# A change to a kernel

A Trainium2 kernel in Tile. Each change is traced through the code before it is run; then its result is given, and at the end why.

## The inputs

From the reference program:

~~~python
D_MODEL = 2048
BATCH = 1
SEQ = 512
DEPTH = 1
CONV_WIDTH = 3
CONV_GROUPS = 8
D_CONV = D_MODEL // 2
HGRN_HEADS = 8
HGRN_DK = 128
HGRN_DV = (D_MODEL // 2) // HGRN_HEADS
D_HGRN_K = HGRN_HEADS * HGRN_DK
D_HGRN_V = HGRN_HEADS * HGRN_DV
CHUNK = 64
D_FF = ((8 * D_MODEL // 3 + 255) // 256) * 256
N_MOD = 6
EPS = 1e-6
SPLITS = (D_CONV, D_CONV, D_CONV, D_HGRN_K, D_HGRN_K, D_HGRN_V, D_HGRN_V, D_MODEL, D_MODEL)
D_IN = sum(SPLITS)
kernel_name = "hybrid_conv_hgrn2_gated_merge_block"
_drawn_inputs = setup_inputs
def setup_inputs(seed: int = 0) -> dict:
    key = jax.random.key(seed)
    ks = jax.random.split(key, 20)
    def nrm(k, shape, fan_in):
        return jax.random.normal(k, shape, jnp.float32) * (fan_in ** -0.5)
    def gain(k, shape):
        return 1.0 + 0.02 * jax.random.normal(k, shape, jnp.float32)
    return {
        "x": jax.random.normal(ks[0], (BATCH, SEQ, D_MODEL), jnp.float32),
        "c": jax.random.normal(ks[1], (BATCH, D_MODEL), jnp.float32),
        "w_ada": nrm(ks[2], (DEPTH, D_MODEL, N_MOD * D_MODEL), D_MODEL) * 0.5,
        "b_ada": 0.02 * jax.random.normal(ks[3], (DEPTH, N_MOD * D_MODEL), jnp.float32),
        "norm_mix_g": gain(ks[4], (DEPTH, D_MODEL)),
        "w_in": nrm(ks[5], (DEPTH, D_MODEL, D_IN), D_MODEL),
        "conv_w": nrm(ks[6], (DEPTH, CONV_WIDTH, D_CONV), CONV_WIDTH),
        "lb_param": jax.random.normal(ks[7], (DEPTH + 1, D_HGRN_K), jnp.float32),
        "gnorm_g": gain(ks[8], (DEPTH, HGRN_DV)),
        "w_conv_out": nrm(ks[9], (DEPTH, D_CONV, D_MODEL), D_CONV),
        "w_hgrn_out": nrm(ks[10], (DEPTH, D_HGRN_V, D_MODEL), D_HGRN_V),
        "w_o": nrm(ks[11], (DEPTH, D_MODEL, D_MODEL), D_MODEL),
        "norm_ffn_g": gain(ks[12], (DEPTH, D_MODEL)),
        "w_ffn_gate": nrm(ks[13], (DEPTH, D_MODEL, D_FF), D_MODEL),
        "w_ffn_up": nrm(ks[14], (DEPTH, D_MODEL, D_FF), D_MODEL),
        "w_ffn_down": nrm(ks[15], (DEPTH, D_FF, D_MODEL), D_FF),
        "norm_final_g": gain(ks[16], (D_MODEL,)),
    }
def setup_inputs(seed=0):
    import zlib
    import numpy as np
    out = dict(_drawn_inputs(seed))
    spreads = {}
    factors = {'norm_mix_g': 7.437,
     'lb_param': 21.726,
     'gnorm_g': 200.0,
     'norm_ffn_g': 64.0,
     'norm_final_g': 24.111}
    for name, (base, spread) in spreads.items():
        noise = np.random.default_rng([zlib.crc32(name.encode()), seed]).standard_normal(out[name].shape)
        drawn = base * np.exp(spread * noise) if base else spread * noise
        out[name] = __import__('jax').numpy.asarray(drawn.astype(out[name].dtype))
    for name, factor in factors.items():
        out[name] = (out[name] * factor).astype(out[name].dtype)
    return out
~~~

## The kernel

This version passes the check below. Parts that the changes do not touch are left out, as marked.

~~~python
from contextlib import ExitStack
import concourse.bass as bass
import concourse.tile as tile
from concourse import mybir
from concourse._compat import with_exitstack
F32 = mybir.dt.float32
F32R = mybir.dt.float32r
U32 = mybir.dt.uint32
AF = mybir.ActivationFunctionType
ALU = mybir.AluOpType
P = 128
T = 512
D = 2048
KC = 16
EPS = 1e-6
LEVELS = (32, 16, 8, 4, 2, 1)
NLV = len(LEVELS) + 1
LOOK = 2
ULOOK = 2
DVE_BUDGET = 2.4
MODS_COST = 1.33
NS = 7
EARLY = 3
TD = 3
RAMP = 6
HCB = 5
COL_C = 0
COL_B = 16
COL_GM = 112
COL_GF = 128
COL_GL = 144
COL_GN = 160
COL_LB = 161
COL_CW = 177
NCOL = 201
GUARD_T = 2.0 ** -32
GUARD_A = 2.0 ** 64 - 2.0 ** 40
GUARD_C = -64.0 * 0.6931471805599453 / GUARD_A
@with_exitstack
def hybrid_block_kernel(ctx: ExitStack, tc: tile.TileContext, xt, cols, wam, war, wst, win, wco, who, wo, wg, wu, wd,
                        cf, out):
    nc = tc.nc
    cnt = [0]
    def nm(s):
        cnt[0] += 1
        return f"{s}{cnt[0]}"
    pp = ctx.enter_context(tc.tile_pool(name="persist", bufs=1, reuse_waits="tile"))
    xpool = ctx.enter_context(tc.tile_pool(name="xact", bufs=8, reuse_waits="tile"))
    s1 = ctx.enter_context(ExitStack())
    r1 = ctx.enter_context(ExitStack())
    cp = r1.enter_context(tc.tile_pool(name="const", bufs=1, side="right", reuse_waits="tile"))
    wmp = r1.enter_context(tc.tile_pool(name="wmod", bufs=2, side="right", reuse_waits="tile"))
    wp = s1.enter_context(tc.tile_pool(name="wts", bufs=3, reuse_waits="tile"))
    bpool = s1.enter_context(tc.tile_pool(name="actb", bufs=5, reuse_waits="tile"))
    opool = r1.enter_context(tc.tile_pool(name="acto", bufs=8, side="right", reuse_waits="tile"))
    hpool = s1.enter_context(tc.tile_pool(name="acth", bufs=16, reuse_waits="tile"))
    pools = {"x": xpool, "b": bpool, "o": opool, "h": hpool}
    def psum_pools(stack, *kinds):
        return [stack.enter_context(tc.tile_pool(name=f"{k}ps{nm('')}", bufs=n, space=bass.MemoryType.PSUM, reuse_waits="tile"))
                for k, n in kinds]
    ps1 = ctx.enter_context(ExitStack())
    psp = {}
    psp["mm"], psp["aux"] = psum_pools(ps1, ("mm", 3), ("aux", 2))
    def act(dt=F32, shape=(P, 2, T), g="b"):
        return pools[g].tile(list(shape), dt, tag="act" + g, name=nm(g))
    def aux(shape=(P, T)):
        return psp["aux"].tile(list(shape), F32, tag="aux", name=nm("x"))
    def mmt(shape=(P, 2, T)):
        return psp["mm"].tile(list(shape), F32, tag="mm", name=nm("m"))
    V, S, G, TE = nc.vector, nc.scalar, nc.gpsimd, nc.tensor
    cfs = cp.tile([P, 640 + 64 * NLV], F32, name="cfs")
    ones = pp.tile([P, P], F32, name="ones")
    col = pp.tile([P, NCOL], F32, name="col")
    nc.sync.dma_start(col, cols)
    nc.sync.dma_start(ones, cf[:, 0:128])
    nc.sync.dma_start(cfs, cf[:, 128:768 + 64 * NLV])
    ident = cfs[:, 0:128]
    rmask = cfs[:, 128:640]
    cms = cfs[:, 640:640 + 64 * NLV].bitcast(U32).rearrange("p (l j) -> p l j", j=64)
    csil = cp.tile([P, KC], F32, name="csil")
    modc = pp.tile([P, 96], F32, name="modc")
    lbc = cp.tile([P, 64], F32, name="lbc")
    smat = cp.tile([P, 2, 4, P], F32, name="smat")
    epsc = pp.tile([P, 1], F32, name="epsc")
    rt = pp.tile([P, T], F32, name="rt")
    accs = pp.tile([P, T], F32, name="accs")
    rowt = rt
    G.memset(epsc, EPS)
    def flat(t):
        return t.rearrange("p a b -> p (a b)")
    wlist = []
    wstate = {"dma": 0, "prep": 0, "use": 0, "raw": {}, "hl": {}}
    def w_dma():
        i = wstate["dma"]
        if i >= len(wlist):
            return
        raw = wp.tile([P, 1024], F32, tag="raw", name=nm("wr"))
        nw = wlist[i].shape[-1]
        nc.sync.dma_start(raw[:, 0:nw], wlist[i])
        wstate["raw"][i] = raw
        wstate["dma"] = i + 1
    def w_prep():
        i = wstate["prep"]
        if i >= len(wlist):
            return
        while wstate["dma"] <= i:
            w_dma()
        raw = wstate["raw"].pop(i)
        hi = wp.tile([P, 4, 256], F32R, tag="hi", name=nm("wh"))
        lo = wp.tile([P, 4, 256], F32R, tag="lo", name=nm("wl"))
        nw = wlist[i].shape[-1]
        S.copy(flat(hi)[:, 0:nw], raw[:, 0:nw])
        V.tensor_tensor(flat(lo)[:, 0:nw], raw[:, 0:nw], flat(hi)[:, 0:nw].bitcast(F32), op=ALU.subtract)
        wstate["hl"][i] = (hi, lo)
        wstate["prep"] = i + 1
    def next_w(look=LOOK):
        i = wstate["use"]
        while wstate["prep"] <= min(i + look, len(wlist) - 1):
            w_prep()
        while wstate["dma"] <= min(i + look + 1, len(wlist) - 1):
            w_dma()
        wstate["use"] = i + 1
        return wstate["hl"].pop(i)
    background = []
    slow = {"gen": None, "rate": 0.0, "credit": 0.0}
    def slow_step(used=0.0, k=None):
        slow["credit"] = min(max(slow["credit"] + slow["rate"] - used, -6.0), 6.0)
        while slow["gen"] is not None and (slow["credit"] >= MODS_COST or k == "all"):
            slow["credit"] -= MODS_COST
            try:
                next(slow["gen"])
            except StopIteration:
                slow["gen"] = None
    def bg(n=1):
        used = 0.0
        for _ in range(n):
            while background:
                try:
                    used += next(background[0]) or 0.0
                    break
                except StopIteration:
                    background.pop(0)
        slow_step(used)
    def drain():
        while background:
            bg()
    def split(src, g="b"):
        hi, lo = act(F32R, g=g), act(F32R, g=g)
        S.copy(flat(hi), flat(src))
        V.tensor_tensor(flat(lo), flat(src), flat(hi).bitcast(F32), op=ALU.subtract)
        return hi, lo
    def kslice(pairs, kc):
        hi, lo = pairs[kc // 2]
        return hi[:, kc % 2, :], lo[:, kc % 2, :]
    ALL = slice(0, T)
    HALF = (slice(0, T // 2), slice(T // 2, T))
    def mm3(ps, w, kc, n, a, first, last, tok=ALL):
        hi, lo = w
        ah, al = a[0][:, tok], a[1][:, tok]
        wh = hi[:, kc, n * P:(n + 1) * P]
        wl = lo[:, kc, n * P:(n + 1) * P]
        TE.matmul(ps, wh, ah, start=first, stop=False)
        TE.matmul(ps, wh, al, start=False, stop=False)
        TE.matmul(ps, wl, ah, start=False, stop=last)
    def proj(pairs, nkq, k0=0, nbg=1):
        ps = mmt()
        for kq in range(nkq):
            w = next_w()
            for kc in range(4):
                a = kslice(pairs, k0 + kq * 4 + kc)
                for n in range(2):
                    mm3(ps[:, n, :], w, kc, n, a, kq == 0 and kc == 0, kq == nkq - 1 and kc == 3)
            bg(nbg)
        return ps
    def proj_tok(pairs, tok, hook):
        ps = mmt()
        for kq in range(4):
            w = next_w()
            for kc in range(4):
                a = kslice(pairs, kq * 4 + kc)
                for n in range(2):
                    mm3(ps[:, n, tok], w, kc, n, a, kq == 0 and kc == 0, kq == 3 and kc == 3, tok)
            hook()
        return ps
    def rstd(ps, n, t, tok=ALL):
        S.activation(t[:, tok], ps, AF.Sqrt, bias=epsc, scale=1.0 / n)
        V.reciprocal(t[:, tok], t[:, tok])
        return t
    def bc2(a):
        return a.unsqueeze(1).to_broadcast([P, 2, T])
    def winblk(j):
        return [win[j, kq] for kq in range(4)]
    panels = [[24], [20, 4, 8], [24, 20, 4, 8], [24, 20, 4, 8], [24, 20, 4, 8]]
    for n in range(KC):
        g = n // 4
        wlist.append(wst[n][:, 0:512 if g else 768])
        if g and n % 4 < len(panels[g]):
            wlist.append(win[panels[g][n % 4], g - 1])
    wlist.extend(win[b, 3] for b in panels[4])
    wlist.extend(winblk(0))
    for hp in range(4):
        if hp:
            wlist.extend(winblk(12 + hp) + winblk(16 + hp) + winblk(24 + hp) + winblk(20 + hp))
        if hp < 3:
            wlist.extend(winblk(5 + hp) + winblk(9 + hp) + winblk(1 + hp))
    for j in range(8):
        wlist.extend(winblk(36 + j))
    for j in range(8):
        wlist.extend([who[j, kq] for kq in range(2)])
    for j in range(8):
        wlist.extend(winblk(28 + j) + [wco[j, kq] for kq in range(2)])
    for j in (0, 1, 2, 3, 4, 5, 6, 7, 6, 7):
        wlist.extend([wo[j, kq] for kq in range(4)])
    S.activation(csil, col[:, COL_C:COL_C + KC], AF.Silu)
    c32 = act()
# ... lines 216 to 219 left out
    for j in range(8):
# ... lines 221 to 223 left out
        S.activation(flat(sq), flat(xp), AF.Square)
        if accx is None:
            accx = sq
        else:
            V.tensor_tensor(flat(accx), flat(accx), flat(sq), op=ALU.add)
        xn.append(xp)
    ms = aux()
    for n in range(2):
        TE.matmul(ms, ones, accx[:, n, :], start=(n == 0), stop=(n == 1))
    rs = rstd(ms, D, rt)
    def mods_mm(n):
        aps = aux()
        for kq in range(4):
            wt = act(g="o")
            nc.sync.dma_start(flat(wt), wam[n, kq])
            wv = flat(wt).rearrange("p (k n) -> p k n", k=4)
            for k in range(4):
                TE.matmul(aps[32 * k:32 * k + 32, 0:256], c32v[:, kq * 4 + k, :], wv[:, k, :],
                          start=(kq == 0), stop=(kq == 3), skip_group_check=True)
        arow = smat[:, n % 2, 0:2, :].rearrange("p a b -> p (a b)")
        S.copy(arow, aps[:, 0:256])
        return arow
    def mods_h(n, arow):
        tps = aux()
        for i in range(2):
            TE.transpose(tps[:, i * P:(i + 1) * P], arow[:, i * P:(i + 1) * P], ident)
        scol = cp.tile([P, 6], F32, name=nm("scol"), tag="scol", bufs=3)
        V.tensor_reduce(scol[:, 0:2], tps[:, 0:256].rearrange("p (i q r) -> p i q r", q=4, r=32)[:, :, :, 0],
# ... lines 252 to 256 left out
        if e == 0:
            V.tensor_tensor(xn[j], xn[j], bc2(rs), op=ALU.mult)
            h.append((act(F32R, g="h"), act(F32R, g="h")))
        hh, hl = h[j]
        V.tensor_scalar(xn[j][:, e, :], xn[j][:, e, :], scol[:, 3:4], scol[:, 4:5], op0=ALU.mult, op1=ALU.add)
# ... lines 262 to 265 left out
    def v_block(ps, w, kq, first, last):
        hi, lo = w
        for kc in range(4):
            ah, al = kslice(h, kq * 4 + kc)
            f, l = first and kc == 0, last and kc == 3
            for t in range(4):
                ts_ = slice(t * P, (t + 1) * P)
                TE.matmul(ps[:, t, :], ah[:, ts_], hi[:, kc, :], start=f and t % 2 == 0, stop=False, skip_group_check=True)
                TE.matmul(ps[:, t, :], al[:, ts_], hi[:, kc, :], start=False, stop=False, skip_group_check=True)
                TE.matmul(ps[:, t, :], ah[:, ts_], lo[:, kc, :], start=False, stop=l, skip_group_check=True)
    def part_add(b, ps):
        if b not in part:
            part[b] = act(F32, (P, 4, 256) if b == 20 else (P, 2, T))
            S.copy(flat(part[b]), flat(ps))
        else:
            V.tensor_tensor(flat(part[b]), flat(part[b]), flat(ps), op=ALU.add)
    def panel(b, kq):
        w = next_w(1)
        if b == 20:
            ps = mmt((P, 4, 256))
            v_block(ps, w, kq, True, True)
        else:
            ps = mmt()
            for kc in range(4):
                a = kslice(h, kq * 4 + kc)
                for m in range(2):
                    mm3(ps[:, m, :], w, kc, m, a, kc == 0, kc == 3)
        part_add(b, ps)
# ... lines 294 to 322 left out
    def vproj():
        ps = mmt((P, 4, 256))
        for kq in range(4):
            v_block(ps, next_w(), kq, kq == 0, kq == 3)
            bg()
        return ps
    def evac_qfg(hp, pq, pf, pg):
        E = act(g="x")
        S.activation(flat(E), flat(pf), AF.Exp, scale=-1.0)
        q = act(g="x")
        S.activation(flat(q), flat(pq), AF.Silu)
        sg = act(g="x")
        S.activation(flat(sg), flat(pg), AF.Silu)
        return q, E, sg
    def evac_v(ps):
        v = act(F32, (P, 4, 256), g="x")
        S.copy(flat(v), flat(ps))
        return v
    o_t = []
    def late(a, lv):
        if lv == NLV - 1:
            return a
        m = LEVELS[lv]
        if len(a.shape) == 2:
            return a.rearrange("p (b j) -> p b j", j=2 * m)[:, :, m:2 * m]
        return a.rearrange("p c (b j) -> p c b j", j=2 * m)[:, :, :, m:2 * m]
    def core(hp, q, E, sg, v):
# ... lines 350 to 367 left out
        L = act(g="x")
# ... lines 369 to 371 left out
        for li in range(0, NLV, 2):
            xs = []
            for lv in range(li, min(li + 2, NLV)):
# ... lines 375 to 379 left out
                X = act()
# ... lines 381 to 389 left out
                V.tensor_tensor(Xv[:, :, m:2 * m], Xv[:, :, m:2 * m], qv[:, :, m:2 * m], op=ALU.mult)
                xs.append((X, X))
                yield 2.4
            for e in range(2):
                sp = aux((P, 2, 4, 64))
                for i, (xa, xb) in enumerate(xs):
                    for c in range(8):
                        pr = 64 * (c % 2)
                        tt = slice(c * 64, c * 64 + 64)
                        TE.matmul(late(sp[pr:pr + 64, i, c // 2, :], li + i), xa[:, e, tt], late(xb[:, e, tt], li + i),
                                  start=True, stop=True, skip_group_check=True)
                for i in range(len(xs)):
                    for pr in (0, 64):
                        mk = late(cms[pr:pr + 64, li + i, :], li + i)
# ... lines 404 to 407 left out
        EA = act(g="x")
        S.activation(flat(EA), flat(L), AF.Exp)
        EB = act(g="x")
# ... lines 411 to 414 left out
        gl = cp.tile([P, 24], F32, name=nm("gl"), tag="gl", bufs=2)
# ... lines 416 to 423 left out
        for e in range(2):
            sp = aux((P, 4, 64))
            for c in range(4):
                TE.matmul(sp[0:64, c, :], EB[:, e, c * 128:c * 128 + 64], EA[:, e, c * 128 + 64:c * 128 + 128],
                          start=True, stop=True, skip_group_check=True)
            S.copy(smat[0:64, e, :, 64:128], sp[0:64, :, :])
        yield 0.3
# ... lines 431 to 436 left out
        for e in range(2):
            tp = aux((P, 3, P))
            for c in range(3):
                TE.transpose(tp[:, c, :], EB[:, e, c * P:(c + 1) * P], ident)
            S.copy(kT[:, e, :, :], tp)
        yield 0.2
        for e in range(2):
            kvp = aux((P, 3, P))
            for c in range(3):
                TE.matmul(kvp[:, c, :], kT[:, e, c, :], v[:, c, e * P:(e + 1) * P], start=True, stop=True)
            V.tensor_copy(st[:, e, 0, :], kvp[:, 0, :])
            for c in (1, 2):
# ... lines 449 to 452 left out
        for e in range(2):
            op = aux((P, 4, P))
            for c in range(4):
                TE.matmul(op[:, c, :], v[:, c, e * P:(e + 1) * P], smat[:, e, c, :], start=True, stop=(c == 0))
                if c:
                    TE.matmul(op[:, c, :], st[:, e, c - 1, :], EA[:, e, c * P:(c + 1) * P], start=False, stop=True)
            V.tensor_copy(ot[:, e, :], op.rearrange("p c j -> p (c j)"))
            yield 0.6
# ... lines 461 to 463 left out
        for e in range(2):
            mp = aux()
            TE.matmul(mp, ones, sq[:, e, :], start=True, stop=True)
            r = rstd(mp, P, rr[:, e, :])
            V.scalar_tensor_tensor(ot[:, e, :], ot[:, e, :], col[:, COL_GN:COL_GN + 1], r, op0=ALU.mult, op1=ALU.mult)
# ... lines 469 to 472 left out
    u_dram = [nc.dram_tensor(f"u_scratch_{j}", (P, 2, T), F32).ap() for j in range(4)]
# ... lines 474 to 493 left out
    def mods():
        for md in range(4):
            for b in range(4):
                acc = act(F32, (P, T))
                for s in range(8):
                    wt = wmp.tile([P, 2, T], F32, tag="wm", name=nm("wm"))
# ... lines 500 to 507 left out
                    yield
                rp = aux()
                TE.matmul(rp[32 * b:32 * b + 32, :], ones[:, 0:32], acc, start=True, stop=True)
                S.copy(rowt[32 * b:32 * b + 32, :], rp[32 * b:32 * b + 32, :])
            tp = aux((P, 4, P))
            for j in range(4):
                TE.transpose(tp[:, j, :], rowt[:, j * P:(j + 1) * P], ident)
            c0 = 32 + 16 * md
            V.tensor_tensor(modc[:, c0:c0 + 16].rearrange("p (b j) -> p b j", j=4),
# ... lines 517 to 522 left out
    for hp in range(4):
        o_t.append(None)
        if hp:
            pq = proj(h, 4)
# ... lines 527 to 532 left out
        drain()
        background.append(core(hp, *qeg, v))
        if hp == 0:
            conv(0)
# ... lines 537 to 539 left out
    for j in range(8):
        ps = proj(h, 4, nbg=2)
        m = act(g="x")
        S.activation(flat(m), flat(ps), AF.Sigmoid)
        m_t.append(m)
    for j in range(8):
        ps = proj(o_t, 2)
        V.tensor_tensor(flat(m_t[j]), flat(m_t[j]), flat(ps), op=ALU.mult)
    u = []
    for j in range(4):
        y = act()
        nc.sync.dma_start(y, u_dram[j])
        u.append(split(y, "o"))
    mg = [None] * 8
    for j in range(8):
        ps = proj(h, 4)
        sa = act()
        S.activation(flat(sa), flat(ps), AF.Sigmoid)
        if j == 7:
            for i in range(7):
                mg[i] = split(m_t[i], "h")
        ps = proj(u, 2)
        V.tensor_tensor(flat(sa), flat(sa), flat(ps), op=ALU.mult)
        V.tensor_tensor(flat(m_t[j]), flat(m_t[j]), flat(sa), op=ALU.add)
        if j == 7:
            mg[j] = split(m_t[j], "h")
    def evac_x1(j, ps, gcol, tok, sqa=None, last=7):
        xp = x1[j]
        for e in range(2):
            n = gcol + 2 * j + e
            V.scalar_tensor_tensor(xp[:, e, tok], ps[:, e, tok], modc[:, n:n + 1], xp[:, e, tok], op0=ALU.mult, op1=ALU.add)
        if sqa is None:
            return None
        sq = sqa()
        S.activation(sq[:, :, tok], xp[:, :, tok], AF.Square)
        if j == 0:
            V.tensor_tensor(accs[:, tok], sq[:, 0, tok], sq[:, 1, tok], op=ALU.add)
        elif j < last:
            for e in range(2):
                V.tensor_tensor(accs[:, tok], accs[:, tok], sq[:, e, tok], op=ALU.add)
        return sq
    def stats_begin(m, tok):
        TE.matmul(m, ones, accs[:, tok], start=True, stop=False)
        return m
    def stats_fin(m, sqs, tok):
        for i, sq in enumerate(sqs):
            for n in range(2):
                TE.matmul(m, ones, sq[:, n, tok], start=False, stop=(n == 1 and i == len(sqs) - 1))
        return rstd(m, D, rt, tok)
    slow_step(k="all")
    r1.close()
    H = T // 2
    r2 = ctx.enter_context(ExitStack())
    wr2 = r2.enter_context(tc.tile_pool(name="wraw2", bufs=3, side="right", reuse_waits="tile"))
    r3 = ctx.enter_context(ExitStack())
    sap = r3.enter_context(tc.tile_pool(name="sacta", bufs=16, side="right", reuse_waits="tile"))
    ulist = []
    def upass(t, hpair, kinds):
        ulist.extend((t[hpair, kq], u, kinds[2 * kq + u]) for kq in range(4) for u in range(2))
    CLK = "C" * 8
    STK = "S" * NS + "C" * (8 - NS)
    passes = [(t, p) for p in range(22) for t in (wg, wu)]
    for half in range(2):
        for t, p in passes[:EARLY]:
            if (t, p) != (wu, 0):
                upass(t, p, CLK)
            elif half == 0:
                upass(t, p, "H" * 8)
    for i, (t, p) in enumerate(passes[EARLY:]):
        upass(t, p, "S" * RAMP + "C" * (8 - RAMP) if i == 0 else STK)
        if t is wg and p % 2 == 0 and p:
            ulist.extend((wd[j, p // 2 - 1], u, "D") for j in range(8) for u in range(2))
    ulist.extend((wd[j, 10], u, "D" if 2 * j + u < TD else "T") for j in range(8) for u in range(2))
    kept = []
    us = {"dma": 0, "prep": 0, "use": 0, "raw": {}, "hl": {}, "pool": None, "after": ()}
    def u_dma():
        i = us["dma"]
        src = ulist[i][0]
        raw = wr2.tile([P, 2, 4, P], F32, tag="raw", name=nm("ur"))
        nc.sync.dma_start(raw, src.rearrange("p (u b n) -> p u b n", u=2, b=4))
        us["raw"][i] = us["raw"][i + 1] = raw
        us["dma"] = i + 2
    sa = [[sap.tile([P, 2, H], F32R, tag="sa", name=nm("sa")) for _ in range(2)] for _ in range(8)]
    sb = []
    pend = []
    def pstep():
        while pend:
            try:
                next(pend[0])
                return
            except StopIteration:
                pend.pop(0)
    def pdrain():
        while pend:
            pstep()
    def a21(j):
        k = 2 * (NS - 1 - j)
        t = sb[NS - 1 - k // 8][k // 4 % 2]
        return t[:, 1 + k % 4, :], t[:, 2 + k % 4, :]
    def aop(j, e, half):
        if half == 0:
            t, i = sa[j], e
        elif j >= NS:
            t, i = sb[j], e
        elif e == 0:
            return a21(j)
        else:
            t, i = sb[j], 0
        return t[0][:, i, :], t[1][:, i, :]
    def h2_direct(j, half, temp):
        tok = HALF[half]
        y = temp()
        V.tensor_tensor(y[:, :, tok], x1[j][:, :, tok], rt[:, tok].unsqueeze(1).to_broadcast([P, 2, H]), op=ALU.mult)
        for e in range(2):
            n = 2 * j + e
            if j % 2 and half == 1:
                V.tensor_scalar(y[:, e, tok], y[:, e, tok], modc[:, 64 + n:65 + n], modc[:, 48 + n:49 + n],
                                op0=ALU.mult, op1=ALU.add)
            else:
                S.activation(y[:, e, tok], y[:, e, tok], AF.Identity, bias=modc[:, 48 + n:49 + n],
                             scale=modc[:, 64 + n:65 + n])
        if half == 0 or j >= NS:
            hi, lo = (sa if half == 0 else sb)[j]
            S.copy(hi, y[:, :, tok])
            V.tensor_tensor(lo, y[:, :, tok], hi.bitcast(F32), op=ALU.subtract)
        else:
            for e in range(2):
                hi, lo = aop(j, e, 1)
                S.copy(hi, y[:, e, tok])
                V.tensor_tensor(lo, y[:, e, tok], hi.bitcast(F32), op=ALU.subtract)
    def stats_a(sq):
        yield
        stats_fin(stats_begin(aux()[:, HALF[0]], HALF[0]), (sq,), HALF[0])
        for j in range(8):
            h2_direct(j, 0, act)
            yield
    x1 = []
    for j in range(8):
        xp = act(g="x")
        nc.sync.dma_start(xp, xt[j])
        x1.append(xp)
        if j < 6:
            evac_x1(j, proj(mg, 4), 32, ALL, act)
    for i, tok in enumerate(HALF):
        for j in (6, 7):
            ps = proj_tok(mg, tok, pstep)
            if j == 7 and i == 1:
                break
            sq = evac_x1(j, ps, 32, tok, act)
        if i == 0:
            pend.append(stats_a(sq))
            for _ in range(3):
                u_dma()
    psB = ps
    pdrain()
    s1.close()
    s2 = ctx.enter_context(ExitStack())
    wp2 = s2.enter_context(tc.tile_pool(name="wts2", bufs=3, reuse_waits="tile"))
    hcp = s2.enter_context(tc.tile_pool(name="hc", bufs=HCB, reuse_waits="tile"))
    tmp = s2.enter_context(tc.tile_pool(name="evt", bufs=2, reuse_waits="tile"))
    s2s = s2.enter_context(ExitStack())
    sbp = s2s.enter_context(tc.tile_pool(name="sactb", bufs=2 * NS, reuse_waits="tile"))
    clp = s2s.enter_context(tc.tile_pool(name="sactc", bufs=2 * (8 - NS), reuse_waits="tile")) if NS < 8 else None
    for j in range(8):
        sb.append([sbp.tile([P, 5, H], F32R, tag="sb", name=nm("sb")) if j < NS else
                   clp.tile([P, 2, H], F32R, tag="sc", name=nm("sc")) for _ in range(2)])
    def hc(dt=F32, shape=(P, 2, T)):
        return hcp.tile(list(shape), dt, tag="hc", name=nm("hc"))
    def u_prep():
        i = us["prep"]
        while us["dma"] <= i:
            u_dma()
        _, u, kind = ulist[i]
        raw = us["raw"].pop(i)[:, u, :, :]
        pool = us["pool"] if kind == "T" else wp2
        shp = [P, 4, P] if kind == "T" else [P, 7, P]
        if kind == "H":
            k = len(kept)
            t = sb[k // 2][k % 2]
            hi, lo = (t[:, 1 + 2 * b:3 + 2 * b, :].rearrange("p a (c n) -> p (a c) n", n=P) for b in range(2))
            kept.append((hi, lo))
        else:
            hi = pool.tile(shp, F32R, tag="hi", name=nm("uh"))
            lo = pool.tile(shp, F32R, tag="lo", name=nm("ul"))
        if kind == "S":
            S.copy(hi[:, 0:3, :], raw[:, 1:4, :])
            sm = wp2.tile([P, 4, P], F32, tag="sm", name=nm("us"), bufs=2)
            V.tensor_tensor(sm[:, 0:2, :], raw[:, 1:3, :], raw[:, 0:1, :].to_broadcast([P, 2, P]), op=ALU.subtract)
            V.tensor_tensor(sm[:, 2, :], sm[:, 1, :], raw[:, 1, :], op=ALU.add)
            V.tensor_tensor(sm[:, 3, :], raw[:, 3, :], sm[:, 2, :], op=ALU.subtract)
            S.copy(hi[:, 3:7, :], sm)
            V.tensor_tensor(lo[:, 0:3, :], raw[:, 1:4, :], hi[:, 0:3, :].bitcast(F32), op=ALU.subtract)
            V.tensor_tensor(lo[:, 3:7, :], sm, hi[:, 3:7, :].bitcast(F32), op=ALU.subtract)
        else:
            with ExitStack() as order:
                for ins in us["after"] if i >= len(ulist) - 12 else ():
                    order.enter_context(tc.issue_after(ins.ins))
                S.copy(hi[:, 0:4, :], raw)
                V.tensor_tensor(lo[:, 0:4, :], raw, hi[:, 0:4, :].bitcast(F32), op=ALU.subtract)
        us["hl"][i] = (hi, lo)
        us["prep"] = i + 1
    def u_ahead(n=ULOOK):
        i = us["use"]
        for k in range(i, min(i + n + 1, len(ulist))):
            if ulist[k][2] == "T" and us["pool"] is None:
                break
            if us["prep"] <= k:
                u_prep()
        while us["dma"] <= min(i + n + 3, len(ulist) - 2):
            u_dma()
    def next_u():
        i = us["use"]
        u_ahead()
        us["use"] = i + 1
        return us["hl"].pop(i)
    def m3(ps, wh, wl, ah, al, first, last):
        TE.matmul(ps, wh, ah, start=first, stop=False, skip_group_check=True)
        TE.matmul(ps, wh, al, start=False, stop=False, skip_group_check=True)
        return TE.matmul(ps, wl, ah, start=False, stop=last, skip_group_check=True)
    def h2_sums(j):
        y = hc(F32, (P, 4, H))
        hi, lo = aop(j, 0, 1)
# ... lines 762 to 773 left out
    def cl_unit(w, j, half, o0, o1, first, last):
        hi, lo = w
        for e in range(2):
            ah, al = aop(j, e, half)
            for o, b in ((o0, 1 + 2 * e), (o1, 2 * e)):
                m3(o, hi[:, b, :], lo[:, b, :], ah, al, first and e == 0, last and e == 1)
    def cl_pass(half, ws=None):
        ps = mmt()
        for j in range(8):
            if ws is None:
                w = next_u()
            else:
                u_ahead(min(j, ULOOK - 1))
                w = ws[j]
            cl_unit(w, j, half, ps[:, 0, HALF[half]], ps[:, 1, HALF[half]], j == 0, j == 7)
            pstep()
        return ps
    PROD = ((0, 0, 0), (1, 1, 2), (2, 4, 5), (3, 5, 4), (4, 2, 6), (5, 3, 3), (6, 6, 1))
    def st_pass(ns=NS):
        ps = psp["st"].tile([P, 8, H], F32, tag="st", name=nm("st"))
        for j in range(8):
            w = next_u()
            if j < ns:
                hi, lo = w
                for o, a_, b_ in PROD:
                    t, i = (sa[j], a_) if a_ < 2 else (sb[j], a_ - 2)
                    m3(ps[:, o, :], hi[:, b_, :], lo[:, b_, :], t[0][:, i, :], t[1][:, i, :],
                       j == 0 and o % 2 == 0, j == 7)
            else:
                cl_unit(w, j, 0, ps[:, 1, :], ps[:, 6, :], False, j == 7)
                cl_unit(w, j, 1, ps[:, 4, :], ps[:, 7, :], False, j == 7)
            pstep()
        pdrain()
        return ps
    def st_evac(ps, c):
        m1 = tmp.tile([P, H], F32, tag="m1", name=nm("e"))
        u3 = tmp.tile([P, H], F32, tag="u3", name=nm("e"))
# ... lines 811 to 818 left out
        V.tensor_tensor(c[:, 1, 0:H], ps[:, 6, :], c[:, 1, 0:H], op=ALU.add)
        if NS < 8:
            V.tensor_tensor(c[:, 1, H:T], ps[:, 7, :], c[:, 1, H:T], op=ALU.add)
        yield
    hid = {}
    def gate_evac(p, ps, c):
        yield from st_evac(ps, c)
        S.activation(flat(c), flat(c), AF.Silu)
        yield
    def up_evac(p, ps, cg):
        c = hc()
        yield from st_evac(ps, c)
        V.tensor_tensor(flat(c), flat(c), flat(cg), op=ALU.mult)
        yield
        yield from hid_split(p, c)
    def hid_split(p, c):
        hi, lo = hc(F32R), hc(F32R)
        S.copy(flat(hi), flat(c))
        yield
        V.tensor_tensor(flat(lo), flat(c), flat(hi).bitcast(F32), op=ALU.subtract)
        hid[p] = (hi, lo)
        yield
    def down(hd, ps):
        for u in range(2):
            hi, lo = next_u()
            hv = hi.rearrange("p a b -> p (a b)")[:, 0:512].rearrange("p (k n) -> p k n", k=2)
            lv = lo.rearrange("p a b -> p (a b)")[:, 0:512].rearrange("p (k n) -> p k n", k=2)
            for k in range(2):
                for n in range(2):
                    ns = slice(n * P, (n + 1) * P)
                    m3(ps[:, n, :], hv[:, k, ns], lv[:, k, ns], hd[u][0][:, k, :], hd[u][1][:, k, :],
                       u == 0 and k == 0, u == 1 and k == 1)
            pstep()
    def ev_x1(j, ps):
        evac_x1(j, ps, 80, ALL)
        yield
    def stats_b():
        sqB = evac_x1(7, psB, 32, HALF[1], hc)
        stats_fin(stats_begin(aux()[:, HALF[1]], HALF[1]), (sqB,), HALF[1])
        yield
        for j in range(8):
            h2_direct(j, 1, hc)
            yield
            yield
    def sums(js):
        for j in js:
            yield from h2_sums(j)
            yield
    pend.append(stats_b())
    cgs = {}
    for half in range(2):
        tok = HALF[half]
        psu = None
        if half == 1:
            psu = cl_pass(1, kept)
        for t, p in passes[:EARLY]:
            if t is wg:
                ps = cl_pass(half)
                if half == 0:
                    cgs[p] = hc()
                S.activation(cgs[p][:, :, tok], ps[:, :, tok], AF.Silu)
            if p == 0 and (t is wg) == (half == 1):
                ps = psu if half == 1 else cl_pass(0)
                V.tensor_tensor(cgs[p][:, :, tok], cgs[p][:, :, tok], ps[:, :, tok], op=ALU.mult)
                if half == 1:
                    pend.append(hid_split(p, cgs.pop(p)))
        pdrain()
        if half == 0:
            pend.append(sums(range(NS - 2)))
    pend.append(sums(range(NS - 2, min(RAMP, NS))))
    ps1.close()
    ps2 = ctx.enter_context(ExitStack())
    psp["st"] = ps2.enter_context(tc.tile_pool(name="stps", bufs=2, space=bass.MemoryType.PSUM, reuse_waits="tile"))
    for i, (t, p) in enumerate(passes[EARLY:]):
        ps = st_pass(NS if i else RAMP)
        if i == 0:
            pend.append(sums(range(min(RAMP, NS), NS)))
        if t is wg:
            cgs[p] = hc()
            pend.append(gate_evac(p, ps, cgs[p]))
        else:
            if p < 21:
                pend.append(up_evac(p, ps, cgs.pop(p)))
        if t is wg and p % 2 == 0 and p:
            hd = [hid.pop(p - 2), hid.pop(p - 1)]
            for j in range(8):
                if j % 2 == 0:
                    dps = psp["st"].tile([P, 4, T], F32, tag="st", name=nm("st"))
                pj = dps[:, 2 * (j % 2):2 * (j % 2) + 2, :]
                down(hd, pj)
                pend.append(ev_x1(j, pj))
            pdrain()
    s2s.close()
    r3.close()
    us["pool"] = ctx.enter_context(tc.tile_pool(name="tailw", bufs=16, reuse_waits="tile"))
    obp = ctx.enter_context(tc.tile_pool(name="tailo", bufs=3, reuse_waits="tile"))
    def up_last(p, ps, cg):
        c = hc()
        hi, lo = hc(F32R), obp.tile([P, 2, T], F32R, tag="lo", name=nm("lo"), bufs=1)
        hid[p] = (hi, lo)
        def fin(tok):
            V.tensor_tensor(c[:, :, tok], c[:, :, tok], cg[:, :, tok], op=ALU.mult)
            return (S.copy(hi[:, :, tok], c[:, :, tok]),
                    V.tensor_tensor(lo[:, :, tok], c[:, :, tok], hi[:, :, tok].bitcast(F32), op=ALU.subtract))
        m1 = tmp.tile([P, H], F32, tag="m1", name=nm("e"))
        u3 = tmp.tile([P, H], F32, tag="u3", name=nm("e"))
        S.copy(m1, ps[:, 0, :])
        V.tensor_tensor(c[:, :, 0:H], ps[:, 1:3, :], m1.unsqueeze(1).to_broadcast([P, 2, H]), op=ALU.add)
        V.tensor_tensor(u3, ps[:, 3, :], c[:, 1, 0:H], op=ALU.add)
        V.tensor_tensor(c[:, 1, 0:H], ps[:, 5, :], c[:, 1, 0:H], op=ALU.add)
        V.tensor_tensor(c[:, 1, 0:H], ps[:, 6, :], c[:, 1, 0:H], op=ALU.add)
        us["after"] = fin(HALF[0])
        with ExitStack() as order:
            for ins in us["after"]:
                order.enter_context(tc.issue_after(ins.ins))
            V.tensor_tensor(c[:, :, H:T], ps[:, 4:6, :], u3.unsqueeze(1).to_broadcast([P, 2, H]), op=ALU.add)
            if NS < 8:
                V.tensor_tensor(c[:, 1, H:T], ps[:, 7, :], c[:, 1, H:T], op=ALU.add)
            fin(HALF[1])
    up_last(21, ps, cgs.pop(21))
    hd = [hid.pop(20), hid.pop(21)]
    def sq_t():
        return obp.tile([P, 2, T], F32, tag="sq", name=nm("sq"))
    def out_half(j):
        return obp.tile([P, 2, H], F32, tag="ob", name=nm("ob"), bufs=14)
    ws = []
    def tail_w(j, u):
        while len(ws) <= 2 * j + u:
            ws.append(next_u())
        return ws[2 * j + u]
    def tail_mm(ps, j, u, tok, fresh=True, to=None):
        hi, lo = tail_w(j, u)
        hv = hi[:, 0:4, :].rearrange("p a b -> p (a b)").rearrange("p (k n) -> p k n", k=2)
        lv = lo[:, 0:4, :].rearrange("p a b -> p (a b)").rearrange("p (k n) -> p k n", k=2)
        for k in range(2):
            for n in range(2):
                ns = slice(n * P, (n + 1) * P)
                ins = m3(ps[:, n, to or tok], hv[:, k, ns], lv[:, k, ns], hd[u][0][:, k, tok], hd[u][1][:, k, tok],
                         fresh and u == 0 and k == 0, u == 1 and k == 1)
        return ins
    st = psp["st"].tile([P, 4, T], F32, tag="st", name=nm("st"))
    for u in range(2):
        for j in range(4):
            tail_mm(st[:, 2 * (j % 2):2 * (j % 2) + 2, :], j, u, HALF[0], j < 2, HALF[j // 2])
    ps2.close()
    psp["aux"], psp["mm"] = psum_pools(ctx, ("aux", 2), ("mm", 3))
    def tail_stats(sqs, tok):
        stats_fin(stats_begin(aux()[:, tok], tok), sqs, tok)
    def emit_out(j, ob, tok):
        V.tensor_tensor(ob, ob, rt[:, tok].unsqueeze(1).to_broadcast([P, 2, H]), op=ALU.mult)
        nc.sync.dma_start(out[j][:, :, tok], ob)
    done = None
    for tok in HALF:
        outs = []
        for j in range(8):
            if tok is HALF[0] and j < 4:
                ps = st[:, 2 * (j % 2):2 * (j % 2) + 2, HALF[j // 2]]
            else:
                ps = mmt()
                for u in range(2):
                    ins = tail_mm(ps, j, u, tok)
            if j == 1 and done is not None:
                with tc.issue_after(ins.ins):
                    tail_stats(*done)
            sqs = (sqs if j == 7 else ()) + (evac_x1(j, ps, 80, tok, sq_t, 6),)
            ob = out_half(j)
            outs.append(ob)
            for e in range(2):
                n = 2 * j + e
                S.activation(ob[:, e, :], x1[j][:, e, tok], AF.Copy, scale=col[:, COL_GL + n:COL_GL + n + 1])
            if done is not None:
                for k in {2: (0, 1), 3: (2, 3), 4: (4, 5), 5: (6, 7)}.get(j, ()):
                    emit_out(k, done_outs[k], HALF[0])
        done, done_outs = (sqs, tok), outs
    tail_stats(*done)
    for j in range(8):
        emit_out(j, outs[j], HALF[1])
def _layout(inputs):
    import numpy as np
    def colm(v):
        return np.asarray(v).reshape(-1, P).T
    def wtile(w, n=256, k=4):
        K, N = w.shape
        r = w.reshape(K // (P * k), k, P, N // n, n).transpose(3, 0, 2, 1, 4)
        return np.ascontiguousarray(r).reshape(N // n, K // (P * k), P, k * n)
# ... lines 1004 to 1022 left out
    for nm_, w in (("wg", g["w_ffn_gate"][0]), ("wu", g["w_ffn_up"][0])):
        r = w.reshape(4, 2, 2, P, 22, 2, P)
        q = np.empty((22, 4, P, 2, 4, P), np.float32)
        for b, (e, n) in enumerate(((0, 1), (0, 0), (1, 1), (1, 0))):
            q[:, :, :, :, b, :] = r[:, :, e, :, :, n, :].transpose(3, 0, 2, 1, 4)
        a[nm_] = q.reshape(22, 4, P, 1024)
    a["wd"] = wtile(g["w_ffn_down"][0])
    cf = np.zeros((P, 768 + 64 * NLV), np.float32)
    cf[:, 0:128] = 1.0
# ... lines 1032 to 1034 left out
    t = np.arange(64)[None]
    for i, m in enumerate(LEVELS):
        cf[:, 768 + 64 * i:832 + 64 * i] = (s // (2 * m) == t // (2 * m)) & (s % (2 * m) < m) & (t % (2 * m) >= m)
    cf[:, 768 + 64 * (NLV - 1):] = s == t
    a["cf"] = cf
    return a
def kernel(**inputs):
# ... lines 1042 to 1045 left out
    from concourse.bass_utils import run_bass_kernel_spmd as _run
    nc = _bacc.Bacc("TRN2", target_bir_lowering=False, num_devices=1)
    arrays, args = {}, []
    for name, a in _layout(inputs).items():
        a = _np.ascontiguousarray(a)
        arrays[f"in_{name}_dram"] = a
        args.append(nc.dram_tensor(f"in_{name}_dram", a.shape, _mybir.dt.from_np(a.dtype), kind="ExternalInput").ap())
    args.append(nc.dram_tensor("out_0_dram", (8, P, 2, T), F32, kind="ExternalOutput").ap())
# ... lines 1054 to 1059 left out
~~~

## The check

Each version is built for the chip and then run in the instruction-level simulator with its race detector on. The run must end, and the outputs must be finite and agree with the reference within bounds. A version can fail by a data race, a semaphore race, a deadlock, NaN or inf, wrong values, a read of memory that it has not written, or a refusal by the build. The simulator fills memory that was never written with NaN and refuses most reads of bytes that still belong to an earlier tile. Tile gives a tile its slot at its first write; tiles of one tag take their slots in the order in which the code first writes them, while other ready work may be reordered; a deadlock over slots is found when the kernel is built. The race detector takes semaphore waits and drains, with what follows from them, as order. Queue order serves between TensorE's matmuls and transposes, except in the row-tile case below; on another engine it does not order a compute instruction's write after an earlier compute instruction's read, whatever the distance. It also counts as data races, when nothing orders them, two engines on one PSUM bank and 32-partition quadrant, reads included; two matmuls from different row tiles of one tiling mode into one bank and quadrant; and two Pool instructions in which different Q7 cores both read or both write the same 16 partitions, the cores being counted from each operand's start partition. A wait on an engine's compute instruction covers its earlier compute instructions. Most reads of SBUF or PSUM bytes last written under another tensor's name are refused, padding included.

## Change 1, to the kernel above

~~~diff
--- before.py
+++ after.py
@@ -19,10 +19,10 @@
 ULOOK = 2
 DVE_BUDGET = 2.4
 MODS_COST = 1.33
-NS = 7
+NS = 8
 EARLY = 3
-TD = 3
-RAMP = 6
+TU = 2
+RAMP = 8
 HCB = 5
 COL_C = 0
 COL_B = 16
@@ -54,6 +54,8 @@
     bpool = s1.enter_context(tc.tile_pool(name="actb", bufs=5, reuse_waits="tile"))
     opool = r1.enter_context(tc.tile_pool(name="acto", bufs=8, side="right", reuse_waits="tile"))
     hpool = s1.enter_context(tc.tile_pool(name="acth", bufs=16, reuse_waits="tile"))
+    sump = s1.enter_context(tc.tile_pool(name="sums", bufs=1, reuse_waits="tile"))
+    sums_ = {"t": sump.tile([P, T], F32, name="accs")}
     pools = {"x": xpool, "b": bpool, "o": opool, "h": hpool}
     def psum_pools(stack, *kinds):
         return [stack.enter_context(tc.tile_pool(name=f"{k}ps{nm('')}", bufs=n, space=bass.MemoryType.PSUM, reuse_waits="tile"))
@@ -83,7 +85,6 @@
     smat = cp.tile([P, 2, 4, P], F32, name="smat")
     epsc = pp.tile([P, 1], F32, name="epsc")
     rt = pp.tile([P, T], F32, name="rt")
-    accs = pp.tile([P, T], F32, name="accs")
     rowt = rt
     G.memset(epsc, EPS)
     def flat(t):
@@ -571,6 +572,7 @@
         if sqa is None:
             return None
         sq = sqa()
+        accs = sums_["t"]
         S.activation(sq[:, :, tok], xp[:, :, tok], AF.Square)
         if j == 0:
             V.tensor_tensor(accs[:, tok], sq[:, 0, tok], sq[:, 1, tok], op=ALU.add)
@@ -579,7 +581,7 @@
                 V.tensor_tensor(accs[:, tok], accs[:, tok], sq[:, e, tok], op=ALU.add)
         return sq
     def stats_begin(m, tok):
-        TE.matmul(m, ones, accs[:, tok], start=True, stop=False)
+        TE.matmul(m, ones, sums_["t"][:, tok], start=True, stop=False)
         return m
     def stats_fin(m, sqs, tok):
         for i, sq in enumerate(sqs):
@@ -609,15 +611,21 @@
         upass(t, p, "S" * RAMP + "C" * (8 - RAMP) if i == 0 else STK)
         if t is wg and p % 2 == 0 and p:
             ulist.extend((wd[j, p // 2 - 1], u, "D") for j in range(8) for u in range(2))
-    ulist.extend((wd[j, 10], u, "D" if 2 * j + u < TD else "T") for j in range(8) for u in range(2))
+    tail0 = len(ulist)
+    torder = [(j, 0) for j in range(TU)] + [(j, 1) for j in range(TU)] + [(j, u) for j in range(TU, 8) for u in range(2)]
+    ulist.extend((wd[j, 10], u, "D" if i < TU else "T") for i, (j, u) in enumerate(torder))
     kept = []
     us = {"dma": 0, "prep": 0, "use": 0, "raw": {}, "hl": {}, "pool": None, "after": ()}
     def u_dma():
         i = us["dma"]
-        src = ulist[i][0]
+        src = ulist[i][0] if i < tail0 else wd[(i - tail0) // 2, 10]
         raw = wr2.tile([P, 2, 4, P], F32, tag="raw", name=nm("ur"))
         nc.sync.dma_start(raw, src.rearrange("p (u b n) -> p u b n", u=2, b=4))
-        us["raw"][i] = us["raw"][i + 1] = raw
+        if i < tail0:
+            us["raw"][i] = us["raw"][i + 1] = raw
+        else:
+            for u in range(2):
+                us["raw"][tail0 + torder.index(((i - tail0) // 2, u))] = raw
         us["dma"] = i + 2
     sa = [[sap.tile([P, 2, H], F32R, tag="sa", name=nm("sa")) for _ in range(2)] for _ in range(8)]
     sb = []
@@ -692,11 +700,12 @@
                 u_dma()
     psB = ps
     pdrain()
+    msB = stats_begin(aux()[:, HALF[1]], HALF[1])
     s1.close()
     s2 = ctx.enter_context(ExitStack())
     wp2 = s2.enter_context(tc.tile_pool(name="wts2", bufs=3, reuse_waits="tile"))
     hcp = s2.enter_context(tc.tile_pool(name="hc", bufs=HCB, reuse_waits="tile"))
-    tmp = s2.enter_context(tc.tile_pool(name="evt", bufs=2, reuse_waits="tile"))
+    tmp = s2.enter_context(tc.tile_pool(name="evt", bufs=1, reuse_waits="tile"))
     s2s = s2.enter_context(ExitStack())
     sbp = s2s.enter_context(tc.tile_pool(name="sactb", bufs=2 * NS, reuse_waits="tile"))
     clp = s2s.enter_context(tc.tile_pool(name="sactc", bufs=2 * (8 - NS), reuse_waits="tile")) if NS < 8 else None
@@ -707,7 +716,7 @@
         return hcp.tile(list(shape), dt, tag="hc", name=nm("hc"))
     def u_prep():
         i = us["prep"]
-        while us["dma"] <= i:
+        while i not in us["raw"]:
             u_dma()
         _, u, kind = ulist[i]
         raw = us["raw"].pop(i)[:, u, :, :]
@@ -854,7 +863,7 @@
         yield
     def stats_b():
         sqB = evac_x1(7, psB, 32, HALF[1], hc)
-        stats_fin(stats_begin(aux()[:, HALF[1]], HALF[1]), (sqB,), HALF[1])
+        stats_fin(msB, (sqB,), HALF[1])
         yield
         for j in range(8):
             h2_direct(j, 1, hc)
@@ -935,17 +944,18 @@
             if NS < 8:
                 V.tensor_tensor(c[:, 1, H:T], ps[:, 7, :], c[:, 1, H:T], op=ALU.add)
             fin(HALF[1])
+    sums_["t"] = obp.tile([P, T], F32, tag="accs", name="accs2", bufs=1)
     up_last(21, ps, cgs.pop(21))
     hd = [hid.pop(20), hid.pop(21)]
     def sq_t():
         return obp.tile([P, 2, T], F32, tag="sq", name=nm("sq"))
     def out_half(j):
         return obp.tile([P, 2, H], F32, tag="ob", name=nm("ob"), bufs=14)
-    ws = []
+    ws = {}
     def tail_w(j, u):
-        while len(ws) <= 2 * j + u:
-            ws.append(next_u())
-        return ws[2 * j + u]
+        while (j, u) not in ws:
+            ws[torder[len(ws)]] = next_u()
+        return ws[j, u]
     def tail_mm(ps, j, u, tok, fresh=True, to=None):
         hi, lo = tail_w(j, u)
         hv = hi[:, 0:4, :].rearrange("p a b -> p (a b)").rearrange("p (k n) -> p k n", k=2)
@@ -958,7 +968,7 @@
         return ins
     st = psp["st"].tile([P, 4, T], F32, tag="st", name=nm("st"))
     for u in range(2):
-        for j in range(4):
+        for j in range(TU):
             tail_mm(st[:, 2 * (j % 2):2 * (j % 2) + 2, :], j, u, HALF[0], j < 2, HALF[j // 2])
     ps2.close()
     psp["aux"], psp["mm"] = psum_pools(ctx, ("aux", 2), ("mm", 3))
@@ -971,7 +981,7 @@
     for tok in HALF:
         outs = []
         for j in range(8):
-            if tok is HALF[0] and j < 4:
+            if tok is HALF[0] and j < TU:
                 ps = st[:, 2 * (j % 2):2 * (j % 2) + 2, HALF[j // 2]]
             else:
                 ps = mmt()
~~~

### Trace

1. Hunks in order.
 - Constants: `NS` 7→8, `RAMP` 6→8, and `TU = 2` replaces `TD = 3`.
 - `accs` leaves `persist` for a one-slot pool `sums` inside `s1`, reached through `sums_["t"]`.
 - `evac_x1` and `stats_begin` read `sums_["t"]`.
 - The tail of `ulist` follows `torder`, and `u_dma` maps each raw tile to two positions of it.
 - `stats_begin` for half 1 moves before `s1.close()` as `msB`, and `stats_b` finishes it.
 - `evt` goes from 2 slots to 1.
 - `u_prep` loops on `i not in us["raw"]`.
 - A new `accs2` sits in `tailo`, `ws` becomes a dict, and the early tail in `st` covers j < 2.

2. Space in the middle stage, bytes per partition.
 - persist is 512 + 832 + 384 + 32 + 2048 = 3808, with small tiles rounded to 32.
 - xact 32768, wraw2 12288, sacta 16·2048 = 32768.
 - wts2 is 3·3584·2 + 2·2048 = 25600.
 - hc 20480, evt 2048, sactb 16·5120 = 81920.
 - The sum is 211680. The Trainium skill's SBUF page leaves about 208 KiB, so about 1,100 bytes remain. Rounding the small tiles to 128 adds 160 and still fits.

3. Space elsewhere. In stage 1 the 2048 bytes of `accs` only change pools. The tail is 3808 + 32768 + 12288 + 25600 + 20480 + 2048 + 65536 (tailw) + 4096 + 12288 + 28672 + 2048 = 209630 or so, which is below the old tail because `evt` shrank. Both fit.

4. `accs` lifetime. Are all half-1 partial sums in place when `msB` is begun? `j < 6` writes ALL, j = 6 writes each half, and the loop breaks at j = 7, i = 1. Square 7 never enters `accs` because `j < last` is false for 7. `stats_fin(msB, (sqB,), HALF[1])` adds it. The first matmul has `start=True`, the rest `start=False`, into one aux bank. No other aux tile is written between them, and each aux tile owns its bank. The later `evac_x1(7, psB, ...)` only looks the tile up and touches none of its bytes, so closing `s1` leaves no late reader.

5. `accs2`. `sums_["t"]` is replaced before the tail. `ev_x1` passes no `sqa`, so it returns before the lookup. In the tail, j = 0 writes `accs[:, tok]` before j = 1..5 add. `tail_stats(*done)` for half 0 is issued at j = 1 of half 1, when only columns H:T have been rewritten. Every byte read was written under `accs2`.

6. `torder` is (0,0),(1,0),(0,1),(1,1),(2,0),(2,1),... `tail0` is even, since every extension adds 8 or 16. DMA at tail0 fills positions 0 and 2, at tail0+2 positions 1 and 3, and at tail0+4 positions 4 and 5. Preparing position 1 finds its key because the look-ahead already issued that DMA.

7. Could the three raw slots block? At use = tail0−1 the bound is tail0+4, so raws 0, 1 and 2 are issued. Use = tail0 prepares position 2, the last reader of raw 0. Use = tail0+1 prepares position 3, then issues raw 3 into raw 0's slot. Use = tail0+3 issues raw 4, after raw 1's last reader. At the end the bound `len(ulist) - 2` stops at raw 7. Each release precedes its reuse in code order.

8. Weights held. Two D pairs sit in the three `wts2` slots and 14 T pairs in 16 `tailw` slots. At tail0−1 the window prepares tail0 and tail0+1, both D. The tail asks for (0,0),(1,0),(0,1),(1,1), which matches `torder`, so the dict fills in step. The later loop takes (2,0) at length 4.

9. `st` in the tail. For j = 0, 1 the targets are rows 0–1 and 2–3, each row one bank, columns 0:H, with `start` on the first product. The readers use `HALF[j // 2]` = HALF[0] as well. Reads end at j = 1, before j = 2 takes an mm tile, so overlapping banks are released in order.

10. NS = 8 in `a21`. j = 7 gives k = 0, `sb[7][0]` slots 1, 2. j = 4 gives k = 6, `sb[7][1]` slots 3, 4. j = 3 gives k = 8, `sb[6][0]`. j = 0 gives k = 14, `sb[6][1]` slots 3, 4. `kept` occupies `sb[0..3]`. `sums(range(6))` runs beside the half-1 closed passes and targets `sb[0..5]`, so the a21 data those passes read stays intact. `sb[j]` slot 0 holds the other half-1 operand.

11. `clp` is None and never used, as `j < NS` always holds. `st_pass(8)` takes only the PROD branch. `ps[:, 7, :]` is unwritten, and both visible readers are under `if NS < 8`. The start flags at o = 0, 2, 4, 6 cover all four banks. j = 7 now carries `stop`.

12. Ramp. `sums(range(6, 8))` is queued, then `st_pass(8)` issues unit j after j calls of `pstep`. Is `sums(7)` issued before unit 7 reads `sb[7]` slots 1..4? Seven steps are available there, and six before unit 6. `sums` yields once after each `h2_sums`. With at most two inner yields, sums 6 ends at step 3 and sums 7 at step 6, in time. With three and work after the last, sums 7 would end at step 8, and unit 7 would read leftover a21 bytes, giving finite wrong values. The yields of `h2_sums` are in left-out lines, so this stays open. The old form needed only sums 5 within five steps.

13. Queue head. `pdrain()` at the end of half 1 empties `hid_split` and the earlier sums, so no older generator delays sums 6. The final `sums(range(8, 8))` is empty.

14. Single `evt` slots. `m1` and `u3` are taken once per evacuation, and the `st_evac` evacuations run one after another in `pend`, with `pdrain()` ending each `st_pass`; `up_last` follows in straight code. The next writer waits only for readers already issued. `hc` peaks at five: two of hid 0, the gate, c and hi; lo takes the gate's slot after the multiply. No cycle appears.

15. Weighing. The tail reordering, the moved sums, the space and the a21 placement close on printed lines. The riskiest new access is unit 7's read of `sb[7]` in the first Strassen pass. The supporting count is seven `pstep` calls after an empty queue, enough if each `h2_sums` has no more than two inner yields. If not, wrong values would be the first failure. The forecast is a pass, with that reservation.

Verdict before the run: it passes the check (chance of passing: 66 in 100).

### Result

The version passed the check.

## Why change 1 passed

A near version deadlocked:

~~~text
DeadlockException: Deadlock detected!
Tile uh3321_25700 (needed by I-25702, InstTensorCopy from kernel.py::743) is waiting for a slot of tag 'hi' of pool 'wts2' (bufs=3); all of that tag's slots are held by uh3308_25601, uh3310_25626, uh3319_25684.
If the tiles on a line above must be live at the same time, raise bufs= for their tag or give some of them another tag.
  line 1060, in kernel: with _tile.TileContext(nc) as tc:
~~~

From that version to this one (the hunks that bear on the fault; 7 others are left out):

~~~diff
--- before.py
+++ after.py
@@ -20,8 +20,8 @@
 DVE_BUDGET = 2.4
 MODS_COST = 1.33
-NS = 7
+NS = 8
 EARLY = 3
-TU = 3
-RAMP = 6
+TU = 2
+RAMP = 8
 HCB = 5
 COL_C = 0
@@ -612,5 +614,5 @@
     tail0 = len(ulist)
     torder = [(j, 0) for j in range(TU)] + [(j, 1) for j in range(TU)] + [(j, u) for j in range(TU, 8) for u in range(2)]
-    ulist.extend((wd[j, 10], u, "D" if i < 4 else "T") for i, (j, u) in enumerate(torder))
+    ulist.extend((wd[j, 10], u, "D" if i < TU else "T") for i, (j, u) in enumerate(torder))
     kept = []
     us = {"dma": 0, "prep": 0, "use": 0, "raw": {}, "hl": {}, "pool": None, "after": ()}
~~~

Each tail weight pair stays live through both halves: `tail_w` keeps it in `ws`, and the loop `for tok in HALF` reads it again. A "D" pair takes one `hi` and one `lo` slot of `wts2`, which has `bufs=3`, so the number of "D" pairs must not exceed three.

The near version wrote `"D" if i < 4`. Its fourth "D" tile, `uh3321_25700`, waits while `uh3308_25601`, `uh3310_25626` and `uh3319_25684` hold every `hi` slot. Likely these are the first three "D" tiles, whose last readers are matmuls of the second half, behind the matmuls that need the fourth. The message names the slots; the pairing comes from the code.

Now `"D" if i < TU` with `TU = 2` gives two "D" pairs, and the other 14 go to `tailw` with 16 slots. The kernel before the change had `TD = 3`, exactly filling the pool.

Space is the other narrow place. With `NS = 8` the middle stage sums to 211680 bytes against about 208 KiB. Keeping `accs` in `persist` and `evt` at two slots would make 215776, too much (not run). The deciding rule, a slot is free only after its tile's last accessor, here its last reader, is Tile's; the message shows which tiles hold the slots.

On a chip. No chip run of this version is shown, and a pass in the simulator leaves that open.

The trace in hindsight. Step 8 decided it: two "D" pairs in three `wts2` slots, 14 "T" pairs in 16. It did not spell out that the pairs live through both halves, which is what makes the count binding. The sum of 211680 bytes, the tail of about 209630 and the `a21` slots recount correctly. Step 12 rested on the left-out yields of `h2_sums`; the pass shows no wrong values came from that ramp on this run. Step 10 placed `kept` in `sb[0..3]` and sums 0 to 5 beside the half-1 passes, but did not test sums against kept weights still unread; that order also lies in `h2_sums`, and the run gave right values.

To carry over. When a change reorders weights that stay live across two passes, count the pairs assigned to each pool against its `bufs`, up to their last reader in the second pass.
